# A change to a kernel

A Trainium2 kernel in raw Bass. Each change is traced through the code before it is run; then its result is given, and at the end why.

## The inputs

From the reference program:

~~~python
D_MODEL = 1024
BATCH = 1
SEQ = 256
DEPTH = 1
GRID_W = 64
CTX_LEN = 256
D_MIX = D_MODEL
RET_DIM = 64
RET_WIDTH = D_MIX // 2
RET_HEADS = RET_WIDTH // RET_DIM
RWKV_DIM = 64
RWKV_WIDTH = D_MIX - RET_WIDTH
RWKV_HEADS = RWKV_WIDTH // RWKV_DIM
DECAY_LORA = 64
ICLR_LORA = 64
GATE_LORA = 128
CHUNK = 128
CONV_W = 3
N_EXPERTS = 16
EC_CAPACITY = 2
D_EXPERT = D_MODEL
ROPE_BASE = 10000.0
NORM_EPS = 1e-6
RWKV_GN_EPS = 64e-5
RET_COLS = 5 * RET_WIDTH
RWKV_SPLITS = (RWKV_WIDTH, RWKV_WIDTH, RWKV_WIDTH, DECAY_LORA, DECAY_LORA, ICLR_LORA, GATE_LORA, GATE_LORA)
RWKV_COLS = sum(RWKV_SPLITS)
D_IN = RET_COLS + RWKV_COLS
DEPTH_2 = 2
HEAD_DIM = 64
N_MIXERS = 4
GROUP_WIDTH = D_MODEL // N_MIXERS
N_HEADS = GROUP_WIDTH // HEAD_DIM
ROPE_THETA = 10000.0
EPS = 1e-6
Q_BLOCK = 128
NEG_INF = -1e30
NSA_CMP_LEN = 32
NSA_CMP_STRIDE = 16
NSA_SLC_LEN = 64
NSA_TOP_N = 16
NSA_WINDOW = 512
NSA_FORCED_LOCAL = 2
DIFF_HALF = HEAD_DIM // 2
MLSTM_CHUNK = 64
MLSTM_CONV = 4
def setup_inputs(seed=0):
    out = dict(first_inputs(seed))
    for name, value in second_inputs(seed + 1).items():
        if name != "x":
            out[name + "_2"] = value
    return out
def setup_inputs(seed=0):
    import zlib
    import numpy as np
    out = dict(_drawn_inputs(seed))
    spreads = {}
    factors = {'rwkv_lnx_b': 5.495,
     'diff_norm_2': 5.199,
     'mlstm_conv_b_2': 4.265,
     'mlstm_norm_2': 7.881,
     'norm_ffn_2': 3.16,
     'nsa_cmp_pos_2': 3.262}
    for name, (base, spread) in spreads.items():
        noise = np.random.default_rng([zlib.crc32(name.encode()), seed]).standard_normal(out[name].shape)
        drawn = base * np.exp(spread * noise) if base else spread * noise
        out[name] = jnp.asarray(drawn.astype(out[name].dtype))
    for name, factor in factors.items():
        out[name] = (out[name] * factor).astype(out[name].dtype)
    return out
~~~

## The kernel

This version passes the check below. Parts that the changes do not touch are left out, as marked.

~~~python
from contextlib import ExitStack
import numpy as np
import concourse.bass as bass
from concourse import mybir
ALU = mybir.AluOpType
ACT = mybir.ActivationFunctionType
AX = mybir.AxisListType.X
F32 = mybir.dt.float32
P = 128
D = 1024
T = 256
KT = D // P
TT = T // P
# ... lines 14 to 16 left out
CTX, LAT = 0, 1
H = 8
HD = 64
C = 64
# ... lines 21 to 24 left out
CAP = 2 * T // NE
STREAM = (
# ... lines 27 to 33 left out
NFT = FF // P
FCH = 6
# ... lines 36 to 53 left out
        at = self.low
# ... lines 55 to 57 left out
    def temp(self, *shape):
        self.high -= int(np.prod(shape))
        assert self.low <= self.high, (self.low, self.high)
        return self.view(self.high, shape)
# ... lines 62 to 72 left out
        end = first + 6 * NE
# ... lines 74 to 84 left out
        self.before = [max((m for m in range(n) if place[m] == place[n]), default=-1) for n in range(len(STREAM))]
        self.count = [place[:n + 1].count(place[n]) for n in range(len(STREAM))]
    def slot(self, n):
        at = self.place[n]
# ... lines 89 to 108 left out
    def link(instruction):
        instruction.then_inc(sem, 1)
        count[0] += 1
        engine.wait_ge(sem, count[0])
    return link
def keep_busy(nc, K, bank, count):
    for _ in range(count):
        nc.tensor.matmul(K.ps[:, bank, :], K.ident, K.ident.unsqueeze(1).broadcast_to([P, 4, P]),
                         start=True, stop=True, skip_group_check=True)
# ... lines 118 to 126 left out
        last = nc.tensor.matmul(bank[32 * s:32 * s + 32], cond[:, k, :], w[:, k, :], start=False, stop=True,
                                tile_position=(0, 32 * s), skip_group_check=True)
# ... lines 129 to 134 left out
        last = nc.tensor.matmul(bank[32 * s:32 * s + 32], K.silu[:, k:k + 1].broadcast_to([P, 32]), w[:, k, :],
                                start=(k < 4), stop=(k >= 4), tile_position=(0, 32 * s), skip_group_check=True)
# ... lines 137 to 139 left out
def modulate_and_norm(nc, K):
    A, W = K.A, K.W
# ... lines 142 to 154 left out
    turned = lambda n: K.ps[:, 4 + n % 4, :].rearrange("p (k t) -> p k t", t=P)
    by = ["dve", "act"]
    with nc.cleanup_on_exit():
# ... lines 158 to 164 left out
        with nc.Block() as block:
# ... lines 166 to 228 left out
            def _(act):
# ... lines 230 to 234 left out
                def scale(k, s):
                    to = K.hT[:, k, T * s:T * s + T]
# ... lines 237 to 260 left out
            def _(dve):
                link = chain(dve, dve_step)
                def keep_modulation(c):
                    dve.wait_ge(mod_made, c + 1)
                    half = slice(4 * (c // 2), 4 * (c // 2) + 4)
                    src = K.ps[:, 2 + c % 2, 0:8].rearrange("p (b s) -> p b s", s=2)
# ... lines 267 to 271 left out
                def scale(k, s):
                    to = K.hT[:, k, T * s:T * s + T]
                    nc.vector.tensor_scalar(to, to, gmod[:, k, s:s + 1], shift[:, k, s:s + 1], ALU.mult, ALU.add)
                def keep_turned(j):
                    dve.wait_ge(hT_made, 2 * j + 1)
                    nc.vector.tensor_copy(piece(2 * j), turned(2 * j)).then_inc(hT_read["dve"], 1)
                dve.wait_ge(silu_done, 1)
                for s in range(2):
                    nc.vector.tensor_copy(cond[:, :, 16 * s:16 * s + 16],
                                          cT[:, KT * s:KT * s + KT].unsqueeze(2).broadcast_to([P, KT, 16])).then_inc(cond_ready, 1)
# ... lines 282 to 305 left out
    A.high = top
def project_and_retain(nc, K):
    A, W = K.A, K.W
# ... lines 309 to 318 left out
    k_dec, turned = A.temp(2, TT, 512), A.temp(2, 512)
    probs = A.view(A.high, (2, 2, 2, 3 * P))
    square = kc_tok
# ... lines 322 to 333 left out
    with nc.cleanup_on_exit():
# ... lines 335 to 343 left out
        with nc.Block() as block:
# ... lines 345 to 479 left out
            def _(act):
                for n, (s, kind, b, dst, how) in enumerate(plain):
                    act.wait_ge(projected, n + 1)
                    src = K.ps[:, n % 8, 0:T] if kind == "T" else K.ps[:, n % 8, :]
# ... lines 484 to 486 left out
                for b in range(4):
# ... lines 488 to 490 left out
                    nc.scalar.activation(square[:, b % 2, :], K.ps[:, 4 + b % 2, :], ACT.Square).then_inc(squared, 1)
# ... lines 492 to 497 left out
            def _(dve):
# ... lines 499 to 521 left out
                def keep_state(d):
                    link(nc.vector.tensor_tensor(q_dec[:, d], qT, q_decay[:, d], ALU.mult))
                    dve.wait_ge(state_made, d + 1)
                    nc.vector.tensor_tensor(state[:, d], K.ps[:, 4 + d, :].rearrange("p (b v) -> p b v", v=P),
                                            K.head_ones.unsqueeze(1).broadcast_to([P, 4, P]), ALU.mult).then_inc(state_kept, 1)
# ... lines 527 to 596 left out
    A.low, A.high = low, high
def project_and_prepare(nc, K):
    A, W = K.A, K.W
    NS = T // C
    K.rwkv_low = A.low
    K.w0, K.w2, K.a2 = A.keep(H), A.keep(512), A.keep(512)
    K.g2 = A.keep(2, 512)
    K.vecs = A.keep(4, 4)
    K.dup_vecs = A.keep(2, H)
    K.masks = A.keep(6, C)
    K.pair_masks = A.keep(2, 2 * C)
    K.reset = A.keep(2, T)
    K.stateT = A.keep(H, HD)
    K.twice = A.keep(P)
    K.fold = K.twice[:, 0:HD]
    K.gn_eps = A.keep(1)
    K.dup_low = A.low
    da, dbk, tot = K.da, K.dbk, K.tot = A.keep(H, T), A.keep(H, NS, 2 * C), A.keep(4, H)
    K.dr = K.prod = None
# ... lines 616 to 625 left out
    half = (slice(0, HD), slice(HD, P))
    RATE = float(np.exp(-0.5))
    jobs = [("TT", b, K.rvT[:, :, b, :], 8 + b) for b in range(4)] + [("T", b, K.rT[:, b, :].unsqueeze(1), b) for b in range(4)]
    with nc.cleanup_on_exit():
# ... lines 630 to 638 left out
        with nc.Block() as block:
# ... lines 640 to 650 left out
            def _(pool):
                nc.gpsimd.memset(K.reset, 1.0).then_inc(cleared, 1)
                pool.wait_ge(cleared, 1)
                nc.gpsimd.memset(K.reset.rearrange("p a (c t) -> p (a c) t", t=C)[:, :, 0:1], 0.0).then_inc(cleared, 1)
# ... lines 655 to 781 left out
            def _(dve):
# ... lines 783 to 798 left out
                def sums(p):
# ... lines 800 to 809 left out
                    to = tot.rearrange("p c h -> p h c")[:, 2 * p:2 * p + 2, :]
# ... lines 811 to 857 left out
    A.high = top
    A.high += KT * 2 * T
def rwkv_prepare_stage(nc, K, s):
    A = K.A
    lat = s == LAT
    NS = T // C
    K.dup_low = A.low
    K.dar = A.keep(2, H, T)
    K.da, K.dr = K.dar[:, 0], K.dar[:, 1]
    K.dbk = A.keep(H, NS, 2 * C)
    K.prod_low = A.low
    K.prod = A.keep(4, T) if lat else None
    K.tot = A.keep(4, H)
# ... lines 871 to 885 left out
    half = (slice(0, HD), slice(HD, P))
    RATE = float(np.exp(-0.5))
    with nc.cleanup_on_exit():
# ... lines 889 to 902 left out
        with nc.Block() as block:
# ... lines 904 to 1005 left out
            def _(act):
# ... lines 1007 to 1025 left out
                def keep_part(c):
                    act.wait_ge(part_made, c + 1)
                    nc.scalar.activation(part[c], K.ps[:, 4 + c, :], ACT.Copy).then_inc(part_kept, 1)
                if lat:
                    keep_part(0)
                for p in range(4):
                    if lat and p == 1:
                        keep_part(1)
                    if lat and p == 2:
# ... lines 1035 to 1037 left out
                        nc.scalar.activation(K.second, K.ps[:, 4, 0:2 * KT], ACT.Copy).then_inc(second_read, 1)
# ... lines 1039 to 1048 left out
            def _(dve):
                link = chain(dve, dve_step)
                lo, hi = half
                def scan(p):
# ... lines 1053 to 1062 left out
                    to = K.tot.rearrange("p c h -> p h c")[:, 2 * p:2 * p + 2, :]
# ... lines 1064 to 1119 left out
    A.high = top
def rwkv_chunks_stage(nc, K, s):
    A = K.A
    lat = s == LAT
    if lat:
        K.y = A.temp(H, T)
    top = A.high
    wide = P if lat else HD
# ... lines 1128 to 1163 stand in the diff
    at = {job: n for n, job in enumerate(jobs)}
    by = lambda name: "dve" if name[0] in "rp" else "act"
    ordinal = [sum(by(other[1]) == by(name) for other in jobs[:n + 1]) for n, (i, name) in enumerate(jobs)]
    heads = lambda ap: ap.rearrange("p (h e) -> p h e", e=HD)
    mask = lambda i: K.masks[:, i, :].unsqueeze(1).broadcast_to([P, H, C])
    half = (slice(0, HD), slice(HD, P))
# ... lines 1170 to 1178 stand in the diff
        made = K.sem(f"c{s}_made")
        took = {"act": K.sem(f"c{s}_act_took"), "dve": K.sem(f"c{s}_dve_took")}
        lm_ready, start_ready, pool_step = K.sem(f"c{s}_lm_ready"), K.sem(f"c{s}_start_ready"), K.sem(f"c{s}_pool_step")
        x_made, x_taken, sa_made, sa_taken = (K.sem(f"c{s}_{n}") for n in ("x_made", "x_taken", "sa_made", "sa_taken"))
        y_made, y_taken, s_made, s_taken = (K.sem(f"c{s}_{n}") for n in ("y_made", "y_taken", "s_made", "s_taken"))
        dve_step = K.sem(f"c{s}_dve_step")
        state_read = y_made if lat else s_made
        with nc.Block() as block:
            @block.tensor
            def _(pe):
                def chunk(step, d):
                    c = step if d == 0 else NS - 1 - step
                    return slice(C * c, C * c + C)
                def straight(bank, lhs, rhs, h, to):
                    for d in range(2):
# ... lines 1194 to 1208 stand in the diff
                        if j:
                            pe.wait_ge(s_taken, j)
                            pe.wait_ge(sa_taken, j)
                        if j + 1 < NS:
                            await_taken(j + 1, "r0")
                    elif j + 1 < NS:
                        await_taken(j + 1, "tv")
                    else:
                        await_taken(j, "xv")
                def x_head(j, h):
                    return straight(X_BANKS[h // 4], lambda d, h: K.da[half[d], h, chunk(j, d)], lambda d, h: K.stateT[half[d], h, :], h, HD * (h % 4))
                def await_sa(j, g):
                    if g == 0:
# ... lines 1222 to 1234 stand in the diff
                    for d in range(2):
                        last = nc.tensor.matmul(K.ps[half[d], Y_BANK, HD * h:HD * h + HD], K.stateT[half[d], h, :],
                                                K.dr[half[d], h, chunk(j, d)], start=(h == 0), stop=False, skip_group_check=True)
                    return last
                def beside_levels(what, j, g):
# ... lines 1240 to 1245 left out
                def beside_head(what, j, h):
# ... lines 1247 to 1254 left out
                    elif what == "y":
                        y_head(j, h)
                def prepare(i, name):
                    par = i % 2
                    bank = banks(i, name)
                    if name == "l":
                        if i:
# ... lines 1262 to 1269 stand in the diff
                                await_taken(i - 1, "xv")
                            if i >= 2:
                                pe.wait_ge(sa_taken, i - 1)
                        else:
                            await_taken(i, "l")
                            if i >= 2:
                                pe.wait_ge(y_taken, i - 1)
                                pe.wait_ge(s_taken, i - 1)
                        per = 512 // wide
                        for h in range(per * int(name[1]), per * int(name[1]) + per):
                            for d in range(2):
                                to = wide * (h % per)
# ... lines 1282 to 1284 left out
                    elif name == "bk":
                        await_taken(i, "r1" if lat else "l")
                        if i >= 2:
                            pe.wait_ge(s_taken, i - 1)
                        for h in range(H):
                            for d in range(2):
                                last = nc.tensor.transpose(K.ps[:, bank[d], HD * h:HD * h + HD], both(d, h, i), K.ident[half[d], half[d]])
# ... lines 1292 to 1300 stand in the diff
                        if i:
                            pe.wait_ge(x_taken, 2 * i)
                        for h in range(H):
                            last = straight(bank[0], lambda d, h: pairs[half[1 - d], par, d, h, 0:HD],
                                            lambda d, h: sav[half[1 - d], par, d, h, :], h, HD * h)
                    elif name[0] == "v":
                        m, g = int(name[1]), int(name[2])
                        what = companion(i, m)
                        beside_levels(what, i - 1, g)
                        pe.wait_ge(lm_ready, LEVELS * i + m + 1)
# ... lines 1311 to 1333 stand in the diff
                    if what == "prepare":
                        prepare(i, name)
                    elif what in ("x", "sa", "y"):
                        beside_levels(what, i, name)
                        for h in group(name):
                            beside_head(what, i, h)
                    elif what == "state":
                        if i == NS - 1:
                            keep_busy(nc, K, 0, 2)
# ... lines 1343 to 1350 stand in the diff
                            for d in range(2):
                                last = nc.tensor.matmul(K.ps[half[d], S_BANK, HD * h:HD * h + HD], bkt[:, par, d, h, :], sav[:, par, d, h, :],
                                                        start=True, stop=True, skip_group_check=True)
                        last.then_inc(s_made, 1)
                        if lat:
                            for h in range(H):
                                for d in range(2):
                                    last = nc.tensor.matmul(K.ps[half[d], Y_BANK, HD * h:HD * h + HD], sav[:, par, d, h, :],
# ... lines 1359 to 1365 stand in the diff
                    act.wait_ge(sa_made, j + 1)
                    for d in range(2):
                        last = nc.scalar.activation(sav[half[d], j % 2, d], heads(K.ps[half[d], SA_BANK, :]), ACT.Copy)
                    last.then_inc(sa_taken, 1)
                for what, i, name in order:
                    par = i % 2
                    if what == "prepare":
                        if by(name) != "act":
                            continue
                        n = at[i, name]
# ... lines 1376 to 1391 stand in the diff
                            for d in range(2):
                                last = nc.scalar.activation(bkt[:, par, d], heads(K.ps[:, b[d], :]), ACT.Copy)
                        elif name == "tv":
                            if i >= 2:
                                act.wait_ge(state_read, i - 1)
# ... lines 1397 to 1406 left out
                    elif what == "state" and lat:
                        act.wait_ge(y_made, i + 1)
                        for d in range(2):
                            c = i if d == 0 else NS - 1 - i
                            last = nc.scalar.activation(K.y[half[d], :, C * c:C * c + C], heads(K.ps[half[d], Y_BANK, :]), ACT.Copy)
                        last.then_inc(y_taken, 1)
# ... lines 1413 to 1429 stand in the diff
                    pool.wait_ge(took["dve"], ordinal[at[i, f"r{g}" if lat else "r0"]])
                    if i >= 2:
# ... lines 1432 to 1456 stand in the diff
                        masked(i + 1, 0)
                        start(i + 1, 0)
                        start(i + 1, 1)
            @block.vector
            def _(dve):
                link = chain(dve, dve_step)
                def add_x(j, g):
                    dve.wait_ge(took["act"], ordinal[at[j, "xv"]])
                    if j:
                        dve.wait_ge(sa_made, j)
                    cols = slice(256 * g, 256 * g + 256)
                    dve.wait_ge(x_made, 2 * j + g + 1)
                    nc.vector.tensor_tensor(x[:, cols], xv[:, j % 2, cols], K.ps[:, X_BANKS[g], 0:256], ALU.add).then_inc(x_taken, 1)
                for what, i, name in order:
                    par = i % 2
# ... lines 1472 to 1474 left out
                    elif what == "prepare" and by(name) == "dve":
                        n = at[i, name]
                        dve.wait_ge(made, n + 1)
                        b = banks(i, name)
                        if name[0] == "r":
                            per = 512 // wide
                            which = slice(per * int(name[1]), per * int(name[1]) + per)
                            if i >= 2:
                                dve.wait_ge(state_read, i - 1)
                            for d in range(2):
                                seen = K.pair_masks[:, d, 0:wide].unsqueeze(1).broadcast_to([P, per, wide])
# ... lines 1486 to 1496 stand in the diff
                    elif what == "update":
                        dve.wait_ge(state_read, i + 1)
                        st = K.stateT
                        link(nc.vector.tensor_tensor(st, st, heads(K.ps[:, S_BANK, :]), ALU.add))
                        nc.vector.tensor_tensor(st, st, K.tot[:, i, :].unsqueeze(2).broadcast_to([P, H, HD]),
                                                ALU.mult).then_inc(s_taken, 1)
    A.high = top
    if not lat:
        A.low = K.dup_low
# ... lines 1506 to 1509 left out
    K.A.high = K.below_latent_v
    rwkv_chunks_stage(nc, K, LAT)
def outputs(nc, K):
    A, W = K.A, K.W
    y, prod, v = K.y, K.prod, K.rvT[:, LAT]
    end = A.t.shape[1]
    A.low = K.rwkv_low
    K.x = A.keep(TT, D)
    K.gt2 = A.keep(D)
    K.base = A.low
    K.h2 = A.keep(TT, D)
# ... lines 1521 to 1523 left out
    K.wr, wr_scaled = A.keep(KT, NE), A.keep(KT, NE)
    assert A.low <= K.prod_low
    junk = sq.rearrange("p h t -> p (h t)").rearrange("p (t d) -> p t d", d=D)
    part, rows, gains, mix = A.temp(4, 512), A.temp(2, D), A.temp(2, D), A.temp(TT, D)
    sums, ms, scales = A.temp(4), A.temp(4), A.temp(4)
    assert A.high >= end - NX * SLOT
    A.high = end - NX * SLOT
# ... lines 1531 to 1534 left out
    half = (slice(0, HD), slice(HD, P))
# ... lines 1536 to 1538 left out
    with nc.cleanup_on_exit():
# ... lines 1540 to 1548 left out
        x_ready, normed, turned, h2T_kept, h2T_copied, logits = (K.sem("o_" + n) for n in (
# ... lines 1550 to 1553 left out
        with nc.Block() as block:
# ... lines 1555 to 1568 left out
            def _(pe):
# ... lines 1570 to 1587 left out
                def fold(m):
# ... lines 1589 to 1600 left out
                def turn(t):
                    pe.wait_ge(normed, t + 1)
                    for q in range(2):
# ... lines 1604 to 1606 left out
                        last.then_inc(turned, 1)
# ... lines 1608 to 1693 left out
            def _(act):
                def square(n):
                    act.wait_ge(centred, n + 1)
                    nc.scalar.activation(pair(sq, n), pair(y, n), ACT.Square).then_inc(squared, 1)
                def keep_part(m):
                    act.wait_ge(part_made, m + 1)
                    nc.scalar.activation(part[:, m, :], K.ps[:, part_bank[m], :], ACT.Copy).then_inc(part_kept, 1)
# ... lines 1701 to 1714 left out
                for m in range(4):
                    act.wait_ge(gate_made, m + 1)
                    nc.scalar.activation(part[:, m, :], K.ps[:, part_bank[m], :], ACT.Copy).then_inc(gate_read, 1)
                take_root(2)
                take_root(3)
                for t in range(TT):
# ... lines 1721 to 1730 left out
                    act.wait_ge(turned, 2 * t + 1)
                    nc.scalar.activation(h2T[:, 0:4, P * t:P * t + P], K.ps[:, 4 + 2 * t, :].rearrange("p (k t) -> p k t", t=P),
                                         ACT.Copy).then_inc(h2T_kept, 1)
            @block.vector
            def _(dve):
# ... lines 1736 to 1776 left out
                for t in range(TT):
# ... lines 1778 to 1782 left out
                    dve.wait_ge(turned, 2 * t + 2)
                    nc.vector.tensor_copy(h2T[:, 4:8, P * t:P * t + P],
                                          K.ps[:, 5 + 2 * t, :].rearrange("p (k t) -> p k t", t=P)).then_inc(h2T_copied, 1)
    A.low = after_h2
    A.high = end
def route_and_experts(nc, K):
    A, W = K.A, K.W
# ... lines 1790 to 1815 left out
    K.x_ready, K.place_free = (x_ready, {1: 1, 0: 2}), (y_made, NE + 1)
# ... lines 1817 to 1823 left out
    def tensor(pe):
        def gather(q):
            cols = slice(P * q, P * q + P)
# ... lines 1827 to 1916 left out
    def scalar(act):
# ... lines 1918 to 1922 left out
        def keep_wide(q):
            for t in range(TT):
                act.wait_ge(wide_made, 2 * q + t + 1)
                nc.scalar.activation(scatter_to[:, q % 2, :, P * t:P * t + P],
                                     K.ps[:, wide_bank(q, t), :].rearrange("p (k t) -> p k t", t=P),
                                     ACT.Copy).then_inc(wide_kept, 1)
# ... lines 1929 to 1933 left out
        nc.scalar.activation(affT[experts_row, :], K.ps[experts_row, 5, 0:T], ACT.Copy).then_inc(affT_kept, 1)
        keep_gathered(0)
        for e in range(NE):
            act.wait_ge(gu_turned, e + 1)
            turned = K.ps[:, 5, :].rearrange("p (c j t) -> p j c t", j=4, t=CAP)
            nc.scalar.activation(gate, turned[:, 0:2], ACT.Silu).then_inc(gated, 1)
# ... lines 1940 to 1961 left out
    def vector(dve, norm_next):
        link = chain(dve, dve_step)
        rows = experts_row
# ... lines 1965 to 1980 left out
        link(nc.vector.tensor_scalar(above[rows], affT[rows], least, 0.0, ALU.is_gt, ALU.add, accum_out=room[rows, 0:1]))
# ... lines 1982 to 1999 left out
        def widen(q):
            for t in range(TT):
# ... lines 2002 to 2004 left out
                nc.vector.tensor_copy(spread[:, t].rearrange("p e (r c) -> p e r c", c=CAP),
                                      w.unsqueeze(2).broadcast_to([P, 4, 4, CAP])).then_inc(wide_ready, 1)
        widen(0)
        for e in range(NE):
# ... lines 2009 to 2015 left out
            turned = K.ps[:, 5, :].rearrange("p (c j t) -> p j c t", j=4, t=CAP)
            nc.vector.tensor_tensor(hidT, gate, turned[:, 2:4], ALU.mult).then_inc(hid_ready, 1)
# ... lines 2018 to 2029 left out
    A.high = top
    A.low = K.base
    return sync, tensor, scalar, vector
def mixing(nc, K, layer):
    A, W = K.A, K.W
    A.low = K.base
# ... lines 2036 to 2086 left out
    at = {name: n for n, name in enumerate(items)}
    by = lambda name: "dve" if name in turns or name in ("f", "qk0", "qk1") else "act"
    ordinal = [sum(by(other) == by(name) for other in items[:n + 1]) for n, name in enumerate(items)]
# ... lines 2090 to 2105 left out
    order = [0, 2, 1, 3]
# ... lines 2107 to 2119 left out
    K.x_ready = (x_ready, {0: 1, 1: 2})
    squared, ms_ready, xrooted, h_ready, t_made, t_kept, t_scaled, first_root = (K.sem(n) for n in (
        "squared", "ms_ready", "xrooted", "h_ready", "t_made", "t_kept", "t_scaled", "first_root"))
    made, took = K.sem("made"), {"act": K.sem("act_took"), "dve": K.sem("dve_took")}
# ... lines 2124 to 2131 left out
    turned, pt_kept, pv_made, o_taken, out_made, dve_step = (K.sem(n) for n in (
        "turned", "pt_kept", "pv_made", "o_taken", "out_made", "dve_step"))
    rot_count = {name: n + 1 for n, name in enumerate(["bq", "bk", "aq", "ks", "dq", "dk"])}
    def sync(sp):
        sp.wait_ge(*place_free)
        for dst, src in rope_in:
            sp.dma_start(dst, src).then_inc(rope_landed, 16)
        for dst, src in rest_in:
            sp.dma_start(dst, src).then_inc(rest_landed, 16)
# ... lines 2141 to 2158 left out
    def tensor(pe, turn_next):
        slot = [-1, None]
        def kept(name):
            pe.wait_ge(took[by(name)], ordinal[at[name]])
# ... lines 2163 to 2183 left out
        def await_bank(name):
            for m in held[at[name]]:
                pe.wait_ge(took[by(items[m])], ordinal[m])
        def half_job(name, i):
# ... lines 2188 to 2190 left out
            if i == 1:
                last.then_inc(made, 1)
        def item(name):
# ... lines 2194 to 2242 left out
            last.then_inc(made, 1)
        def score(u):
# ... lines 2245 to 2249 left out
            if kind == "diff":
                pe.wait_ge(rotated, rot_count["bk"])
# ... lines 2252 to 2264 left out
            else:
# ... lines 2266 to 2269 left out
                for head in range(4):
                    rows = slice(HD * (head % 2), HD * (head % 2) + HD)
                    b = head // 2
                    lhs, rhs = {"cmp": lambda: (zT[rows, b, q], kcT[rows, 0:15]),
# ... lines 2274 to 2279 left out
        def turn(u):
# ... lines 2281 to 2292 left out
            last.then_inc(turned, 1)
# ... lines 2294 to 2333 left out
        for u in range(NU):
# ... lines 2335 to 2349 left out
            if u == 12:
                ws.extend(W.take(pe) for _ in range(2))
                for m in late_takers:
                    pe.wait_ge(took[by(items[m])], ordinal[m])
# ... lines 2354 to 2470 left out
    def vector(dve, meanwhile, norm_next):
        link = chain(dve, dve_step)
        def rotate(name):
            src, dst, _, cos, sin = turns[name]
# ... lines 2475 to 2483 left out
        def maxima(u):
# ... lines 2485 to 2490 left out
            src = K.ps[:, 0:2, :].rearrange("p a (b t) -> p (a b) t", t=T)
            if kind == "cmp":
                link(nc.vector.memset(s[:, :, 15:16], NEG))
                s, src, m = s[:, :, 0:15], src[:, :, 0:15], cmp_bias[:, t, 0:15]
                n = 15
            else:
                src, m = src[:, :, 0:n], bias[:, 1 if kind == "dil" else 0, t, 0:n]
# ... lines 2498 to 2546 left out
        def output(u):
# ... lines 2548 to 2555 left out
            src = by_head(K.ps[:, 4 + u % 2, 0:256])
# ... lines 2557 to 2580 left out
        def convolve():
            dve.wait_ge(took["act"], ordinal[at["j7"]])
            for b in range(2):
                u, to = zT[:, 10 + b, :], uc[:, b, :]
# ... lines 2585 to 2647 left out
        for t in range(TT):
            heads = by_head(o[:, t, 512:768])
# ... lines 2650 to 2673 left out
    A.high = top
    return sync, tensor, scalar, vector, turn_first, norm_first
def feed_forward(nc, K, layer):
    A, W = K.A, K.W
    A.low = K.base
# ... lines 2679 to 2692 left out
    UNITS = 2 * FCH
    pairs = lambda u: min(2, NFT // 2 - 2 * (u // 2)) if u < UNITS else min(2, NFT // 2 - 2 * (u - UNITS))
    START = STREAM.index(("w_gate_2", FCH * layer))
# ... lines 2696 to 2705 left out
    sums_ready, made, took, first_kept = (K.sem(n) for n in (
        "block_sums_ready", "made", "took", "first_kept"))
# ... lines 2708 to 2713 left out
    K.x_ready, K.place_free = (x_ready, {1: 1, 0: 2}), (y_made, 7)
# ... lines 2715 to 2905 left out
        to = block_sums[:, v % 2]
# ... lines 2907 to 2934 left out
        link = chain(dve, dve_step)
# ... lines 2936 to 3000 left out
        bank = lambda name: K.ps[:, int(name[1]) - 1, :]
# ... lines 3002 to 3034 left out
    A.high = top
# ... lines 3036 to 3038 left out
        parts, K.both = [], {}
# ... lines 3040 to 3071 left out
    K = Kept()
    K.nc, K.dram, K.out = nc, dram, out
    K.A = Arena(nc, 127 * 256)
    K.W = WeightStream(nc, dram)
    K.out_stored = nc.alloc_semaphore("out_stored")
    K.ps = nc.alloc_psum_tensor("psum", [P, 8, 512], F32)
    A = K.A
    K.ident = A.keep(P)
    K.ones = A.keep(P)
    K.head_ones = A.keep(P)
    K.sel = A.keep(2)
    K.mixT = A.keep(KT, T)
    K.glT = A.keep(2, T)
    K.conv = A.keep(16, 3)
    K.gains = K.glT[:, 0, 0:4 * KT].rearrange("p (n k) -> p n k", k=KT)
    column = lambda n, count: K.conv.rearrange("p a b -> p (a b)")[:, KT * n:KT * (n + count)]
    K.silu, K.second, K.scale2 = column(0, 1), column(1, 2), column(3, 1)
    K.shift2 = K.second[:, 0:KT]
    K.rvT = A.temp(2, 4, T)
    K.below_latent_v = A.high + 4 * T
    K.rT = A.temp(4, T)
    K.rkT = A.temp(4, 2 * T)
    K.wlT = A.temp(2 * T)
    K.alT = A.temp(2 * T)
    K.hT = A.temp(KT, 2 * T)
    for n, stage in enumerate(STAGES):
        K.stage = n + 1
# ... lines 3099 to 3129 left out
    at = np.cumsum([0, 512, 512, 512, 64, 64, 64, 128, 128])
# ... lines 3131 to 3162 left out
    at = np.cumsum([0] + sizes)
# ... lines 3164 to 3171 left out
    half = NFT // 2
# ... lines 3173 to 3221 left out
    for dim in (64, 32):
        inv = 1.0 / (10000.0 ** (np.arange(0, dim, 2, dtype=np.float32) / dim))
# ... lines 3224 to 3228 left out
    back = (np.arange(TT)[None, :, None] * P + lane[:, None, None]) - np.arange(T)[None, None, :]
# ... lines 3230 to 3250 left out
~~~

## The check

Each version is built for the chip and then run in the instruction-level simulator with its race detector on. The run must end, and the outputs must be finite and agree with the reference within bounds. A version can fail by a data race, a semaphore race, a deadlock, NaN or inf, wrong values, a read of memory that it has not written, or a refusal by the build. The simulator fills memory that was never written with NaN and refuses most reads of bytes that still belong to an earlier tile. The race detector takes semaphore waits and drains, with what follows from them, as order. Queue order serves between TensorE's matmuls and transposes, except in the row-tile case below; on another engine it does not order a compute instruction's write after an earlier compute instruction's read, whatever the distance. It also counts as data races, when nothing orders them, two engines on one PSUM bank and 32-partition quadrant, reads included; two matmuls from different row tiles of one tiling mode into one bank and quadrant; and two Pool instructions in which different Q7 cores both read or both write the same 16 partitions, the cores being counted from each operand's start partition. A wait on an engine's compute instruction covers its earlier compute instructions. Most reads of SBUF or PSUM bytes last written under another tensor's name are refused, padding included.

## Change 1, to the kernel above

~~~diff
--- before.py
+++ after.py
@@ -1128,36 +1128,34 @@
     pairs = A.temp(2, 2, H, wide)
     sav, bkt = A.temp(2, 2, H, HD), A.temp(2, 2, H, HD)
     l_sb, lm = A.temp(2, 512), A.temp(2, 512)
-    inv = A.temp(2, 2, H, HD)
-    v_sb, x = (K.w2, K.a2) if lat else (A.temp(512), A.temp(512))
+    inv, vt = A.temp(2, H, HD), A.temp(2, 2, 2 * P)
+    x = K.a2 if lat else A.temp(512)
     xv = A.temp(2, 512)
     LEVELS = 5
     NS = T // C
-    START = 3
+    START = 2
     halves = ("r0", "r1") if lat else ("r0",)
-    bank_of = {"l": (6, 7), "r0": (4, 5), "r1": (6, 7), "tv": (4,), "bk": (6, 7), "xv": (4,)}
+    bank_of = {"l": (7,), "r0": (4, 5), "r1": (6, 7), "tv": (4,), "bk": (6, 7), "xv": (4,)}
     X_BANKS, SA_BANK, Y_BANK, S_BANK = (5, 4), 5, 6, 7
     beside = {0: "x", 1: "sa", 2: "y" if lat else None}
-    order = [("prepare", 0, n) for n in ("l",) + halves + ("tv", "bk")]
+    order = [("prepare", 0, n) for n in ("l",) + halves + ("tv",)]
     for i in range(NS):
         more = i + 1 < NS
         for m in range(LEVELS):
-            order += [("prepare", i, f"v{m}{g}") for g in range(2)]
+            order += [("prepare", i, f"{n}{m}{g}") for g in range(2) for n in "v"]
             if m == 2 and i:
                 order += [("state", i - 1, "")]
-            if m == 4 and more:
-                order += [("prepare", i + 1, "tv")]
             order += [("prepare", i, f"p{m}{g}") for g in range(2)]
-            if m == 0 and more:
-                order += [("prepare", i + 1, "l")]
+            if m == 0:
+                order += [("prepare", i, "bk")]
             if m == 1:
-                order += [("prepare", i, "xv")]
+                order += ([("prepare", i + 1, "l")] if more else []) + [("prepare", i, "xv")]
             if m == 2:
                 order += ([("update", i - 1, "")] if i else []) + ([("prepare", i + 1, "r0")] if more else [])
             if m == 3 and more and lat:
                 order += [("prepare", i + 1, "r1")]
             if m == 4 and more:
-                order += [("prepare", i + 1, "bk")]
+                order += [("prepare", i + 1, "tv")]
     order += [("x", NS - 1, g) for g in range(2)] + ([("y", NS - 1, g) for g in range(2)] if lat else [])
     order += [("sa", NS - 1, g) for g in range(2)] + [("state", NS - 1, ""), ("update", NS - 1, "")]
     jobs = [(i, name) for what, i, name in order if what == "prepare"]
@@ -1170,9 +1168,7 @@
     group = lambda g: range(4 * g, 4 * g + 4)
     companion = lambda i, m: beside.get(m) if i else None
     def banks(i, name):
-        if name[0] == "v":
-            return (2 - 2 * int(name[2]) + (int(name[1]) == 0),)
-        if name[0] == "p":
+        if name not in bank_of:
             return (2, 3) if name[2] == "0" else (0, 1)
         return bank_of[name]
     with nc.cleanup_on_exit():
@@ -1194,15 +1190,9 @@
                         last = nc.tensor.matmul(K.ps[half[d], bank, to:to + HD], lhs(d, h), rhs(d, h),
                                                 start=True, stop=True, skip_group_check=True)
                     return last
-                def crossed(bank, lhs, rhs, h, to):
-                    for d in range(2):
-                        last = nc.tensor.matmul(K.ps[half[1 - d], bank, to:to + HD], lhs(d, h), rhs(d, h),
-                                                start=True, stop=True, skip_group_check=True)
-                    return last
                 def await_taken(i, name):
                     pe.wait_ge(took[by(name)], ordinal[at[i, name]])
                 square = lambda t: lambda d, h: t[half[d], HD * h:HD * h + HD]
-                opposite = lambda t: lambda d, h: t[half[1 - d], HD * h:HD * h + HD]
                 both = lambda d, h, i: K.dbk[half[d], h, i if d == 0 else NS - 1 - i, :]
                 def await_x(j, g):
                     if g == 0:
@@ -1222,13 +1212,10 @@
                         pe.wait_ge(x_taken, 2 * j + 2)
                         await_taken(j, f"p{LEVELS - 1}1")
                 def sa_head(j, h):
-                    return straight(SA_BANK, lambda d, h: inv[half[d], j % 2, 0, h, :], square(x), h, HD * h)
+                    return straight(SA_BANK, lambda d, h: inv[half[d], j % 2, h, :], square(x), h, HD * h)
                 def await_y(j, g):
                     if g == 0:
-                        if j + 2 < NS:
-                            await_taken(j + 2, "l")
-                        elif j + 1 < NS:
-                            await_taken(j + 1, "bk")
+                        await_taken(min(j + 1, NS - 1), "bk")
                         if j:
                             pe.wait_ge(y_taken, j)
                 def y_head(j, h):
@@ -1262,8 +1249,7 @@
                             await_taken(i - 1, "bk")
                         a, b = lambda d, h: K.da[half[d], h, chunk(i, d)], lambda d, h: both(d, h, i)[:, C * d:C * d + C]
                         for h in range(H):
-                            straight(bank[0], a, b, h, HD * h)
-                            last = crossed(bank[1], a, b, h, HD * h)
+                            last = straight(bank[0], a, b, h, HD * h)
                     elif name[0] == "r":
                         if name == "r0":
                             if i:
@@ -1292,9 +1278,9 @@
                     elif name == "tv":
                         await_taken(i, "r0")
                         for b in range(4):
-                            for d in range(2):
-                                last = nc.tensor.matmul(K.ps[half[1 - d], bank[0], P * b:P * b + P], K.rvT[:, s, b, chunk(i, d)], K.ident,
-                                                        start=True, stop=True, skip_group_check=True)
+                            nc.tensor.transpose(K.ps[half[0], bank[0], P * b:P * b + P], K.rvT[:, s, b, chunk(i, 1)], K.ident)
+                            last = nc.tensor.matmul(K.ps[half[1], bank[0], P * b:P * b + P], K.rvT[:, s, b, chunk(i, 0)], K.ident,
+                                                    start=True, stop=True, skip_group_check=True)
                     elif name == "xv":
                         await_taken(i, halves[-1])
                         await_taken(i, "tv")
@@ -1311,23 +1297,26 @@
                         if m:
                             await_taken(i, f"p{m - 1}{g}")
                         else:
-                            pe.wait_ge(start_ready, START * i + 2 + g)
+                            pe.wait_ge(start_ready, START * i + 1 + g)
+                            if i:
+                                await_taken(i - 1, f"p{LEVELS - 1}{g}")
                         for h in group(g):
-                            last = crossed(bank[0], square(lm[:, (i + m) % 2]), lambda d, h: inv[half[d], par, 0, h, :], h, HD * (h % 4))
-                            if h % 4 == 3:
-                                last.then_inc(made, 1)
+                            side, to = half[h % 2], 2 * P + HD * (h % 4 // 2)
+                            for d in range(2):
+                                last = nc.tensor.matmul(K.ps[side, bank[d], to:to + HD], lm[half[d], (i + m) % 2, HD * h:HD * h + HD], inv[half[d], par, h, :],
+                                                        start=True, stop=True, skip_group_check=True)
                             beside_head(what, i - 1, h)
-                        return
+                        for n in range(2):
+                            last = nc.tensor.transpose(K.ps[:, bank[n], 3 * P:4 * P], inv[:, par, 4 * g + 2 * n:4 * g + 2 * n + 2, :], K.ident)
                     else:
                         m, g = int(name[1]), int(name[2])
-                        turned, v = lambda d, h: inv[half[1 - d], par, 1, h, :], opposite(v_sb)
                         await_taken(i, f"v{m}{g}")
-                        if m == 0 and i:
-                            await_taken(i - 1, f"p{LEVELS - 1}{g}")
                         for h in group(g):
-                            last = straight(bank[0], turned, v, h, HD * (h % 4))
-                            if m < LEVELS - 1:
-                                last = crossed(bank[1], v, turned, h, HD * (h % 4))
+                            side, n = half[h % 2], h % 4 // 2
+                            for d in range(2):
+                                turned = vt[side, g, n, P + HD * d:P + HD * d + HD]
+                                last = nc.tensor.matmul(K.ps[half[d], bank[h % 2], HD * n:HD * n + HD], turned, vt[side, g, d, HD * n:HD * n + HD],
+                                                        start=True, stop=True, skip_group_check=True)
                     last.then_inc(made, 1)
                 for what, i, name in order:
                     par = i % 2
@@ -1343,8 +1332,8 @@
                         pe.wait_ge(sa_taken, i + 1)
                         if i + 2 < NS:
                             await_taken(i + 2, "l")
-                        elif i + 1 < NS:
-                            await_taken(i + 1, "bk")
+                        else:
+                            await_taken(min(i + 1, NS - 1), "bk")
                         if i:
                             pe.wait_ge(s_taken, i)
                         for h in range(H):
@@ -1359,7 +1348,7 @@
                                                             pairs[:, par, d, h, HD:P], start=False, stop=True, skip_group_check=True)
                             last.then_inc(y_made, 1)
                         if i == NS - 1:
-                            keep_busy(nc, K, 0, 3)
+                            keep_busy(nc, K, 0, 1)
             @block.scalar
             def _(act):
                 def keep_sa(j):
@@ -1376,16 +1365,14 @@
                         act.wait_ge(made, n + 1)
                         b = banks(i, name)
                         if name[0] == "v":
-                            cols = slice(256 * int(name[2]), 256 * int(name[2]) + 256)
-                            nc.scalar.activation(v_sb[:, cols], K.ps[:, b[0], 0:256], ACT.Copy).then_inc(took["act"], 1)
+                            nc.scalar.activation(vt[:, int(name[2])], K.ps[:, b[0]:b[0] + 2, 2 * P:4 * P], ACT.Copy).then_inc(took["act"], 1)
                             if companion(i, int(name[1])) == "sa" and name[2] == "1":
                                 keep_sa(i - 1)
                             continue
                         if name == "l":
                             if i >= 2:
                                 act.wait_ge(lm_ready, LEVELS * (i - 1))
-                            nc.scalar.activation(l_sb[:, par], K.ps[:, b[0], :], ACT.Copy)
-                            last = nc.scalar.activation(inv[:, par, 1], heads(K.ps[:, b[1], :]), ACT.Copy)
+                            last = nc.scalar.activation(l_sb[:, par], K.ps[:, b[0], :], ACT.Copy)
                         elif name == "bk":
                             if i >= 2:
                                 act.wait_ge(s_made, i - 1)
@@ -1413,17 +1400,6 @@
             @block.gpsimd
             def _(pool):
                 link = chain(pool, pool_step)
-                def turned_start(i):
-                    par = i % 2
-                    pool.wait_ge(took["act"], ordinal[at[i, "l"]])
-                    if i:
-                        pool.wait_ge(lm_ready, LEVELS * (i - 1) + 3)
-                    for d in range(2):
-                        rows = half[1 - d]
-                        link(nc.gpsimd.tensor_tensor(inv[rows, par, 1], inv[rows, par, 1],
-                                                     K.pair_masks[rows, 1 - d, 0:C].unsqueeze(1).broadcast_to([HD, H, C]), ALU.mult))
-                    nc.gpsimd.tensor_tensor(inv[:, par, 1], inv[:, par, 1], K.fold.unsqueeze(1).broadcast_to([P, H, C]),
-                                            ALU.add).then_inc(start_ready, 1)
                 def start(i, g):
                     par = i % 2
                     which = slice(4 * g, 4 * g + 4)
@@ -1432,25 +1408,24 @@
                         pool.wait_ge(sa_made, i - 1)
                     if g == 0:
                         pool.wait_ge(lm_ready, LEVELS * i + 1)
-                    from_pairs = lambda d: nc.gpsimd.tensor_tensor(inv[half[d], par, 0, which], pairs[half[d], par, d, which, 0:HD],
+                    from_pairs = lambda d: nc.gpsimd.tensor_tensor(inv[half[d], par, which], pairs[half[d], par, d, which, 0:HD],
                                                                    K.fold[half[d]].unsqueeze(1).broadcast_to([HD, 4, C]), ALU.add)
                     link(from_pairs(0))
                     from_pairs(1).then_inc(start_ready, 1)
-                    pool.wait_ge(start_ready, START * i + 2 + g)
+                    pool.wait_ge(start_ready, START * i + 1 + g)
                 def masked(i, m):
+                    if m == 0:
+                        pool.wait_ge(took["act"], ordinal[at[i, "l"]])
                     earlier = at[i, f"v{m - 2}1"] if m >= 2 else at[i - 1, f"v{LEVELS + m - 2}1"] if i else -1
                     if earlier >= 0:
                         pool.wait_ge(made, earlier + 1)
                     nc.gpsimd.tensor_tensor(heads(lm[:, (i + m) % 2]), heads(l_sb[:, i % 2]), mask(m), ALU.mult).then_inc(lm_ready, 1)
-                turned_start(0)
                 masked(0, 0)
                 start(0, 0)
                 start(0, 1)
                 for i in range(NS):
                     masked(i, 1)
                     masked(i, 2)
-                    if i + 1 < NS:
-                        turned_start(i + 1)
                     masked(i, 3)
                     masked(i, 4)
                     if i + 1 < NS:
@@ -1486,11 +1461,9 @@
                                 done = nc.vector.tensor_tensor(pairs[:, par, d, which, :],
                                                                K.ps[:, b[d], :].rearrange("p (h e) -> p h e", e=wide), seen, ALU.mult)
                         else:
-                            m, g = int(name[1]), int(name[2])
-                            which = slice(4 * g, 4 * g + 4)
-                            kinds = 2 if m < LEVELS - 1 else 1
-                            src = K.ps[:, b[0]:b[0] + kinds, 0:256].rearrange("p k (h e) -> p k h e", e=HD)
-                            done = nc.vector.tensor_tensor(inv[:, par, 0:kinds, which, :], inv[:, par, 0:kinds, which, :], src, ALU.add)
+                            g = int(name[2])
+                            to = inv[:, par, 4 * g:4 * g + 4, :].rearrange("p (n q) e -> p n q e", q=2)
+                            done = nc.vector.tensor_tensor(to, to, K.ps[:, b[0]:b[0] + 2, 0:P].rearrange("p q (n e) -> p n q e", e=HD), ALU.add)
                         done.then_inc(took["dve"], 1)
                     elif what == "x":
                         add_x(i, name)
~~~

### Trace

1. Hunks in order.
- Buffers: `inv` drops to (2, H, HD). `vt` (2, 2, 2P) is new and `v_sb` goes. `START` is 2 and `l` uses bank 7 only. `bk(i)` moves after p0 of its own iteration, `l(i+1)` to m=1 and `tv(i+1)` to the end of m=4.
- `banks`: v and p share (2,3) for g=0 and (0,1) for g=1.
- `crossed` and `opposite` go; `sa_head` indexes the smaller `inv`.
- `await_y` and `state` await `bk(min(...))` where they awaited other jobs.
- `l` makes one product. `tv` is a transpose plus an identity matmul.
- v and p are rewritten with PE transposes of `inv`; `keep_busy` goes from 3 to 1.
- ACT copies two half banks to `vt`, and `l` has one copy.
- Pool loses `turned_start`, and `masked` gains the `l` wait.
- DVE adds the p results from two banks.

2. Layout of the v step. For head h, `side = half[h % 2]`, n = h%4//2. The matmul for d reads rows half[d] and writes `K.ps[side, bank[d], 256+64n]`. The product is lm_d^T · inv_d, as in the old `crossed` call. Transpose n turns `inv[:, par, 4g+2n:4g+2n+2, :]`, 128 by 128, into `bank[n]` columns 384:512. Output partition is 64q+e, output column 64d+row. So the transpose of head 4g+2n+q, direction d, sits at half[q], columns 384+64d. ACT copies columns 256:512 of both banks. Then `vt[side, g, n, P + HD*d ...]` is the turned inverse, and `vt[side, g, d, HD*n ...]` is the product. All four (d, n) blocks on both sides are written, so the copy reads no unwritten PSUM and fills all of `vt[:, g]` before p reads it.

3. The p step: stationary and moving operands both start on `side`, as a matmul needs. The output is inv_d · v in half[d], `bank[h%2]`, column 64n. DVE reads `[:, b:b+2, 0:P]` as "p n q e", which is bank q and column block n, for head 2n+q. `to` is split `(n q)`. The heads agree. Is a three-free-dimension PSUM operand legal for `tensor_tensor`? `turned[:, 2:4]` in the `hidT` line, with strides over j, c and t, already has that form. It has one PSUM tensor input.

4. Do different row tiles meet in one bank and quadrant? In v, row tile d goes to `bank[d]` only. In p, row tile h%2 goes to `bank[h%2]` only. Banks 0 and 2 see only rows 0-63, banks 1 and 3 only rows 64-127, in the 64-row mode. The transposes use all 128 rows, another tiling mode, and TensorE order serves there. The Trainium skill's PSUM page says `first_mm` clears bits and not data. Nothing accumulates in these banks, so the 256:384 columns survive the later transposes.

5. Bank reuse in v and p. p(m,g) waits for v(m,g) taken by ACT. v(m,g) waits for `p{m-1}{g}` taken by DVE. At m=0, i>0 the added `await_taken(i - 1, f"p{LEVELS - 1}{g}")` covers the previous iteration. `vt[:, g]` is overwritten by ACT only after `made` for the new v, which follows the old p's matmuls on PE. `inv` is written by DVE after p's `made`, later than the transposes that read it. Both are closed.

6. `made` count: v no longer returns early; `last` is the second transpose and the common `last.then_inc(made, 1)` fires once. Companion matmuls now come before it. Could that cycle? v00 of i=1 awaits `r0(1)` for x(0). v01 awaits `tv(1)`, which is issued at the end of i=0 and taken by ACT before v00. `add_x` needs `xv(0)` and `x_made`, not v's `made`. In v10, sa(0) needs x_taken 2 and p41(0), both earlier. No cycle appears.

7. Bank 7 and bank 6, lat, NS=4.
- i=0: r1(0) awaits l(0). bk(0) awaits r1(0). l(1) awaits bk(0). r1(1) awaits l(1).
- i=1: bk(1) awaits r1(1); l(2) awaits bk(1). y(0) in bank 6 awaits bk(1). state(0) awaits sa_taken 1 and l(2), issued in m=1, before it. r1(2) awaits l(2), y_taken 1, s_taken 1.
- i=3: no l(4). state(2) awaits bk(3); y(2) awaits bk(3). state(3) awaits bk(3) and s_taken 3; y(3) awaits bk(3) and y_taken 3.

Does anything clear bank 6 bits between `y_head` h=0 and the closing matmuls of `state`? `l` is no longer in bank 6, bk(i) is before m=2 and r1(i+1) after, so nothing does. In the context stage bk(i) awaits l(i) and, from i=2, s_taken i-1; the chain is the same.

8. Banks 4 and 5: r0(i+1) awaits xv(i) and, from i+1=2, sa_taken i; tv(i+1) awaits r0(i+1). x(i) group 1 in bank 4 awaits tv(i+1). xv(i+1) awaits tv(i+1) and x_taken 2(i+1). At the end, x(3) awaits xv(3). tv's ACT copy waits state_read i, that is state(i-1), issued at m=2 of i, before it refills `sav`. The tv values match: chunk of d=1 to half[0], d=0 to half[1].

9. Pool. Removing `turned_start` removes an `l` wait and a `lm_ready` wait. Who orders the `l_sb` read now? `masked(i, 0)` has `took["act"]` for `l(i)`, and m=1..4 follow it. ACT refills `l_sb` at i>=2 after lm_ready 5(i-1). `start` increments run 2i+1 and 2i+2, and PE waits `START * i + 1 + g`: 1, 2, then 3, 4, up to 7, 8. These match with one incrementer.
Can different Q7 cores overlap? `from_pairs` starts at partition 64 while `masked` starts at 0. `start` with g=0 waits lm_ready 5i+1, d=0 is linked, and each `start` ends by waiting `start_ready`, so each pair is ordered.
`start(i+1, g)` overwrites the `inv` slot of i-1. It waits sa_made i for i+1>=2, and the `r` wait on DVE covers p4(i-1).

10. `lm` reuse: `masked(i, m)` waits for `v{m-2}1`, or v31 and v41 of i-1 for m=0 and 1. The `lm` index (i+m)%2 agrees with 5i+m. `l(i+1)` at m=1 is taken well before `masked(i+1, 0)`. masked(i,2) needs v01 only, so no wait points forward.

11. Space and operands: `inv` 1024 plus `vt` 1024 floats equals the old 2048, and context saves 512. The transpose input is [P, 2, 64], contiguous, 128 columns. Whether the builder's transpose takes a third dimension is not printed; the hardware pattern is legal, and matmul already takes a 3-D moving operand in `keep_busy`. That is a small open risk. `keep_busy` in bank 0 follows sa(3), which awaited p41(3).

12. No fault was found. The riskiest access is the shared v/p banks with mixed row tiles, closed by `bank[d]` in v, `bank[h % 2]` in p and the added `p{LEVELS - 1}{g}` wait. The forecast is a pass, with the 3-D transpose operand as the remaining doubt.

Verdict before the run: it passes the check (chance of passing: 86 in 100).

### Result

The version passed the check. It also gave the right result on a Trainium2 chip.

## Why change 1 passed

A near version was refused by the build:

~~~text
AssertionError: matmul: the stationary operand (lhsT) lowers to [[32512, 128], [-192, 2], [1, 64]], which must be a [K, M] pattern with exactly one free dimension (got 3 dims including the partition dim); slice or rearrange lhsT so its free dims merge (the compiler back end: "RHS AP can only have one free dimension")
  line 1493, in rwkv_context: rwkv_chunks_stage(nc, K, CTX)
  line 1184, in rwkv_chunks_stage: @block.tensor
  line 1332, in _: prepare(i, name)
  line 1286, in prepare: last = nc.tensor.transpose(K.ps[:, bank[0], P * b:P * b + P], two, K.ident)
~~~

From that version to this one (the hunks that bear on the fault; 6 others are left out):

~~~diff
--- before.py
+++ after.py
@@ -1282,7 +1279,7 @@
                         await_taken(i, "r0")
                         for b in range(4):
-                            chunks = K.rvT[:, s, b, :].rearrange("p (c t) -> p c t", t=C)
-                            two = chunks[:, NS - 1 - i::2 * i - NS + 1, :][:, 0:2, :]
-                            last = nc.tensor.transpose(K.ps[:, bank[0], P * b:P * b + P], two, K.ident)
+                            nc.tensor.transpose(K.ps[half[0], bank[0], P * b:P * b + P], K.rvT[:, s, b, chunk(i, 1)], K.ident)
+                            last = nc.tensor.matmul(K.ps[half[1], bank[0], P * b:P * b + P], K.rvT[:, s, b, chunk(i, 0)], K.ident,
+                                                    start=True, stop=True, skip_group_check=True)
                     elif name == "xv":
                         await_taken(i, halves[-1])
@@ -1302,27 +1299,22 @@
                         else:
                             pe.wait_ge(start_ready, START * i + 1 + g)
+                            if i:
+                                await_taken(i - 1, f"p{LEVELS - 1}{g}")
                         for h in group(g):
-                            side, to = half[h % 2], P + HD * (h % 4 // 2)
+                            side, to = half[h % 2], 2 * P + HD * (h % 4 // 2)
                             for d in range(2):
                                 last = nc.tensor.matmul(K.ps[side, bank[d], to:to + HD], lm[half[d], (i + m) % 2, HD * h:HD * h + HD], inv[half[d], par, h, :],
                                                         start=True, stop=True, skip_group_check=True)
-                            if h % 4 == 3:
-                                last.then_inc(made, 1)
                             beside_head(what, i - 1, h)
-                        return
-                    elif name[0] == "t":
-                        g = int(name[2])
                         for n in range(2):
-                            last = nc.tensor.transpose(K.ps[:, bank[0], 2 * P + P * n:2 * P + P * n + P], inv[:, par, 4 * g + 2 * n:4 * g + 2 * n + 2, :], K.ident)
+                            last = nc.tensor.transpose(K.ps[:, bank[n], 3 * P:4 * P], inv[:, par, 4 * g + 2 * n:4 * g + 2 * n + 2, :], K.ident)
                     else:
                         m, g = int(name[1]), int(name[2])
                         await_taken(i, f"v{m}{g}")
-                        await_taken(i, f"t{m}{g}")
-                        if m == 0 and i:
-                            await_taken(i - 1, f"p{LEVELS - 1}{g}")
                         for h in group(g):
-                            side, to = half[h % 2], HD * (h % 4 // 2)
+                            side, n = half[h % 2], h % 4 // 2
                             for d in range(2):
-                                last = nc.tensor.matmul(K.ps[half[d], bank[h % 2], to:to + HD], tr[side, h // 2, d, :], v_sb[side, d, h // 2, :],
+                                turned = vt[side, g, n, P + HD * d:P + HD * d + HD]
+                                last = nc.tensor.matmul(K.ps[half[d], bank[h % 2], HD * n:HD * n + HD], turned, vt[side, g, d, HD * n:HD * n + HD],
                                                         start=True, stop=True, skip_group_check=True)
                     last.then_inc(made, 1)
~~~

The change feeds new patterns to the PE transpose. The likeliest break was the pattern of its data, which is the stationary operand. The message gives the rule: lhsT must be `[K, M]` with exactly one free dimension.

The near version's `tv` passed `two`, the pair of chunks taken with step `2 * i - NS + 1`. At i=0 with NS=4 that step is -3 chunks of 64, hence `[-192, 2], [1, 64]`. The two dimensions cannot merge, and the build refused.

Here `tv` takes one chunk at a time: `K.rvT[:, s, b, chunk(i, 1)]` is transposed into `half[0]`, and `K.rvT[:, s, b, chunk(i, 0)]` goes by matmul against `K.ident` into `half[1]`. Each stationary operand is a plain run of 64 columns.

The other transpose, of `inv[:, par, 4 * g + 2 * n:4 * g + 2 * n + 2, :]`, spans two adjacent heads. `[64, 2], [1, 64]` merges into one run of 128, so it meets the same rule.

On timing, rows 0-63 and 64-127 stay in separate banks through `bank[d]` and `bank[h % 2]`. The added `await_taken(i - 1, f"p{LEVELS - 1}{g}")` guards the shared v/p banks at m=0.

The trace in hindsight. The forecast was right. One clause of step 1 is inexact: `state` does not swap another job for `bk`. It keeps its wait for `l(i+2)` and for `bk(i+1)`, and gains only `bk(NS - 1)` at the last step, as step 7 has it. Steps 4 and 5 closed the bank sharing, step 7 the reuse of banks 6 and 7, and step 9 the Pool waits.

Step 11 left the real build risk open and leaned on the wrong comparison: "matmul already takes a 3-D moving operand in `keep_busy`". The message names a transpose's data as the stationary operand, so the moving operand proves nothing. The fact that closes it is that the head pitch of 64 equals the run of 64, which merges to 128 contiguous columns. Step 8 checked the values of `tv` but not the form of its stationary operands, which are single chunks of 64. The pass settles the doubt about the `inv` transpose.

To carry over. When a change adds a TensorE transpose or matmul whose stationary operand spans several blocks, write its free dimensions as step and count, and check for every loop trip that they merge into one.
